# A change to a kernel

A Trainium2 kernel in Tile. Each change is traced through the code before it is run; then its result is given, and at the end why.

## The inputs

From the reference program:

~~~python
D_MODEL = 1024
BATCH = 1
SEQ = 1024
DEPTH = 1
GRID_W = 64
HEAD_DIM = 64
D_MIX = D_MODEL
C_WIDTH = D_MIX // 4
A_WIDTH = ((D_MIX - C_WIDTH) // 2 // HEAD_DIM) * HEAD_DIM
B_WIDTH = D_MIX - C_WIDTH - A_WIDTH
A_HEADS = A_WIDTH // HEAD_DIM
B_HEADS = B_WIDTH // HEAD_DIM
NA_KH = 8
NA_KW = 16
POOL_WINDOWS = (2, 4, 8, 16)
N_POOL_GROUPS = 4
POOL_CH = C_WIDTH // N_POOL_GROUPS
R_W = 32
R_A = 32
R_G = 64
DECAY_SCALE = math.exp(-0.5)
GN_EPS = 64e-5
IN_WIDTH = 3 * A_WIDTH + 3 * B_WIDTH + R_W + R_A + R_G + C_WIDTH
N_GROUPS = 4
EXPERTS_PER_GROUP = 8
N_EXPERTS = N_GROUPS * EXPERTS_PER_GROUP
TOP_K = 2
D_EXPERT = 512
MOE_BLOCK = 128
ALPHA = (2 * DEPTH) ** 0.25
BETA = (8 * DEPTH) ** -0.25
LN_EPS = 1e-5
NEG_INF = -1e30
kernel_name = "hybrid_natten_rwkv7_pool_hmoe_encoder"
~~~

The reference program's inputs, by name, type and shape:

~~~text
x: float32 [1, 1024, 1024]
c: float32 [1, 1024]
w_mod: float32 [1, 1024, 6144]
b_mod: float32 [1, 6144]
w_in: float32 [1, 1024, 2688]
na_rpb: float32 [1, 6, 15, 31]
rw_conv: float32 [1, 3, 1152]
rw_w0: float32 [1, 2, 384]
rw_w_up: float32 [1, 2, 32, 384]
rw_a0: float32 [1, 2, 384]
rw_a_up: float32 [1, 2, 32, 384]
rw_g_up: float32 [1, 64, 384]
rw_k_k: float32 [1, 384]
rw_k_a: float32 [1, 384]
rw_r_k: float32 [1, 6, 64]
rw_gn_gain: float32 [1, 384]
rw_gn_bias: float32 [1, 384]
pool_w: float32 [1, 4, 64, 64]
pool_scale: float32 [1, 256]
w_out: float32 [1, 1024, 1024]
ln1_gain: float32 [1, 1024]
ln1_bias: float32 [1, 1024]
ln2_gain: float32 [1, 1024]
ln2_bias: float32 [1, 1024]
moe_w_group: float32 [1, 1024, 4]
moe_b_group: float32 [1, 4]
moe_w_expert: float32 [1, 1024, 32]
moe_b_expert: float32 [1, 32]
moe_w_gate: float32 [1, 32, 1024, 512]
moe_w_up: float32 [1, 32, 1024, 512]
moe_w_down: float32 [1, 32, 512, 1024]
~~~

## The kernel

This version passes the check below. Parts that the changes do not touch are left out, as marked.

~~~python
import itertools
import math
from contextlib import ExitStack, nullcontext
import numpy as np
import concourse.bass as bass
import concourse.tile as tile
from concourse import mybir
F32 = mybir.dt.float32
F32R = mybir.dt.float32r
I32 = mybir.dt.int32
AF = mybir.ActivationFunctionType
OP = mybir.AluOpType
AX = mybir.AxisListType
PSUM = bass.MemoryType.PSUM
DRAM = bass.MemoryType.DRAM
D = 1024
S = 1024
# ... lines 18 to 24 left out
NB, NPRE, NX, NY, NP = 3, 3, 4, 3, 50
NEG = -1e30
_CONST_COLS = {}
def _consts():
# ... lines 29 to 91 left out
    add("ecol", np.stack([p, 4 * p, np.where(p < NPRE, p, 0), p >= NPRE, p == 0], axis=1))
    add("m3", np.broadcast_to((128 * np.arange(8)[:, None] + np.array([0, 32, 64])).reshape(1, 24), (128, 24)))
    add("before", np.broadcast_to(2 * np.arange(1, 16) + (3 - NPRE), (128, 15)))
# ... lines 95 to 107 left out
class Builder:
# ... lines 109 to 152 left out
    def load_w(self, wp, c0, to=None):
# ... lines 154 to 157 left out
        hi, lo = ((to or wp).tile([128, D], F32, name=n, bufs=3).bitcast(F32R).rearrange("p (k n) -> p k n", k=8)
# ... lines 159 to 180 left out
    def phase1(self):
# ... lines 182 to 185 left out
        self.wd = dt("wd", 2, 3, 128, 2, 1040)
# ... lines 187 to 189 left out
        with ExitStack() as ctx:
# ... lines 191 to 197 left out
            with pool("xs", 2, side="right") as xs:
# ... lines 199 to 209 left out
                for tt in range(8):
                    xt = (xs.tile([128, D], F32, name="xt", bufs=XTB) if tt < XTB else
                          wp.tile([128, D], F32, name=("w_h", "w_l")[tt % 2]))
# ... lines 213 to 343 left out
    def norm_rows(self, pool, src, sums, junk, dst, gain, bias, alone, out_sum):
        nc, n = self.nc, -1.0 / D
# ... lines 346 to 351 left out
        nc.scalar.activation(mv[:, 2:3], mv[:, 1:2], AF.Sqrt, bias=self.eps[:, 0:1], scale=1.0 / D)
# ... lines 353 to 382 left out
    def pool_branch(self, st, ps, g, h):
# ... lines 384 to 388 left out
        W = S + 16
        a = st.tile([128, W], F32, name="pa", bufs=1)
        b = st.tile([128, W], F32, name="pb", bufs=1)
        nc.vector.tensor_add(a[:, 1:W], h[:, 0:W - 1], h[:, 1:W])
        cur, other, lo, hi = a, b, 1, W
# ... lines 394 to 408 left out
        y = st.tile([128, W], F32, name="pa", bufs=1)[:, 0:S]
# ... lines 410 to 451 left out
    def lora(self, ps, lb):
        nc, C = self.nc, self.C
        for d in range(2):
# ... lines 455 to 462 left out
            for ct in range(3):
# ... lines 464 to 479 left out
                nc.sync.dma_start(self.wd[d, ct], wf)
# ... lines 481 to 490 left out
    def natten(self, hp, at, ps):
# ... lines 492 to 494 left out
        for h in range(2):
            src = bass.AP(tensor=self.rpbd.tensor, offset=self.rpbd.offset + (2 * hp + h) * 15 * 8192 + 63,
# ... lines 497 to 568 left out
    def rwkv_prep(self, hp, pp, ps, exact):
# ... lines 570 to 618 left out
        for d in range(2):
            incl = slice(1, 65) if d == 0 else slice(0, 64)
            excl = slice(0, 64) if d == 0 else slice(1, 65)
            for nh in range(2):
                ns = slice(512 * nh, 512 * nh + 512)
                wa = pp.tile([128, 2, 8, 65], F32, name="wa", bufs=2)
                nc.sync.dma_start(wa.rearrange("p a c j -> p a (c j)"), self.wd[d, hp][:, :, 520 * nh:520 * nh + 520])
# ... lines 626 to 684 left out
    def rwkv_solve(self, am, rp, first=False):
# ... lines 686 to 701 left out
        T = rp.tile([128, 32, 32], F32, name="T")
# ... lines 703 to 717 left out
    def rwkv_inverse(self, am, t, rp, tp, ps):
# ... lines 719 to 737 left out
        for g in range(4):
            lo, y1 = self.lo, self.y1
# ... lines 740 to 747 left out
            for h in range(2):
                for b in range(2):
                    nc.scalar.activation(y1[Q(h, b), :, Q(h, 1 - b)], py[Q(h, b), :, 0:32], AF.Copy, scale=-1.0)
            px = ps.tile([128, 4, 64], F32, name="g")
            for j in range(4):
                c = 4 * g + j
                nc.tensor.matmul(px[:, j], y1[:, j], te[:, c:c + 2].rearrange("p c s -> p (c s)"), start=True, stop=True)
# ... lines 755 to 758 left out
    def rwkv_scan(self, hp, am, tt, rp, ps, after, yp=None):
# ... lines 760 to 782 left out
        def direction(d):
            B, K = slice(64 * d, 64 * d + 64), slice(64 - 64 * d, 128 - 64 * d)
            at = lambda step: divmod(step if d == 0 else 15 - step, 4)
            def start(step):
                g, j = at(step)
# ... lines 788 to 790 left out
                for h in range(2):
                    nc.tensor.matmul(p[B, 0, H[h]], am[:, j, h, B], sv[:, j, H[h]], start=h == 0, stop=step == 0,
                                     skip_group_check=True)
                return p
            def output(step, p, S0):
                g, j = at(step)
# ... lines 797 to 814 left out
            for step in range(16):
                g, j = at(step)
                zr, sv, bt = group(d, g)
                if j == (2 if d == 0 else 1) and step < 12:
# ... lines 819 to 825 left out
                if S0 is not None and step < 15:
# ... lines 827 to 837 left out
                last = step, p, S0
                if step == 15:
# ... lines 840 to 842 left out
                pn = start(step + 1)
                yield
                sn = self.sn[d][step % 2]
# ... lines 846 to 852 left out
                yield "step"
            output(*last)
        def run():
# ... lines 856 to 858 left out
            while live:
                ends = 0
                for it in list(live):
# ... lines 862 to 865 left out
                    ends += got == "step"
# ... lines 867 to 904 left out
    def phase3_weights(self, p3, wp, mk):
        nc, I = self.nc, self.I
        self.wo = []
        for k in range(8):
            w = mk.tile([128, D], F32, name=("m_l", "m_h")[k % 2])
            r = 128 * (0, 1, 2, 3, 4, 6, 7, 5)[k]
            nc.sync.dma_start(w, I["w_out"][0, r:r + 128, :])
            self.wo.append(self.split(wp, w, [128, D], f"wo{k}", 1, (nc.gpsimd, nc.vector)[WOE[k]]))
        self.rows = p3.tile([128, 3, D], F32, name="rows")
        nc.sync.dma_start(self.rows[:, 2], self.rows_d[2])
        for i, nm in enumerate(("ln1_gain", "ln1_bias")):
            nc.sync.dma_start(self.rows[:, i], I[nm][0:1, :].to_broadcast([128, D]))
# ... lines 917 to 922 left out
    def phase3(self, p3, wo, mk, ps):
        nc, tc, I, C = self.nc, self.tc, self.I, self.C
        rows = self.rows
        with ExitStack() as ctx:
            def first(x, **k):
                p = ctx.enter_context(tc.tile_pool(name=f"w{x}", bufs=1, reuse_waits="tile", **k))
                w = p.tile([128, 3 * 4096 + x * D], F32, name=f"w{x}")
# ... lines 930 to 935 left out
            row1 = wk.tile([128, D], F32, name="row1", bufs=1)
            g1 = wk.tile([128, D], F32, name="g1", bufs=1)
            def load(tt):
                ts = slice(128 * tt, 128 * tt + 128)
                m = mk.tile([128, 7, 128], F32, name="m", bufs=MB)
                got = nc.sync.dma_start(m, self.mixd[:, :, ts].rearrange("k p t -> p k t")).ins
                t = wk.tile([128, D], F32, name="t", bufs=4)
                nc.sync.dma_start(t, I["x"][0, ts, :])
                if tt == 0:
                    nc.sync.dma_start(g1, self.rows_d[0])
                    nc.sync.dma_start(row1, self.rows_d[1])
                return m, t, got
            loaded = [load(tt) for tt in range(LA)]
            alone = lambda tt: tt >= ALONE
            def project(tt):
                if tt + LA < 8:
                    loaded.append(load(tt + LA))
                m, t, got = loaded[tt]
                mh, ml = (mk.tile([128, D], F32, name=n).bitcast(F32R).rearrange("p (k t) -> p k t", k=8)
# ... lines 955 to 976 left out
            def norms(tt, x1, sm, cum):
                ts = slice(128 * tt, 128 * tt + 128)
                u = wk.tile([128, D], F32, name="u", bufs=3)
# ... lines 980 to 1013 left out
    def route_tile(self, tt, pl, cum, wk, ps):
# ... lines 1015 to 1065 left out
        if cum is not None:
            new = tile(32, "cum")
            V.tensor_add(new, cum, A)
            return new
        return A
    def router(self, tc):
        nc, I = self.nc, self.I
        self.rtc = tc
        with ExitStack() as ctx:
            p = ctx.enter_context(tc.tile_pool(name="rt", bufs=1))
            ps = ctx.enter_context(tc.tile_pool(name="psr", bufs=2, space=PSUM))
            self.expert_load(2, (self.wg[2], self.wu[2], self.wd[2]), range(3))
            self.route(p, ps)
    def route(self, p, ps):
# ... lines 1080 to 1091 left out
        low = p.tile([1, NPRE], I32, name="low")
        for x in range(NPRE):
# ... lines 1094 to 1106 left out
        V.scalar_tensor_tensor(nB, C["kbase"], NPRE - 0.5, nB, op0=OP.is_gt, op1=OP.mult)
# ... lines 1108 to 1110 left out
        V.tensor_scalar(tot[:, 1:2], tot[:, 1:2], float(NPRE - 1), None, op0=OP.add)
# ... lines 1112 to 1116 left out
        V.tensor_scalar(col(5), col(3), 2.0, float(3 - NPRE) + 4096.0, op0=OP.mult, op1=OP.add)
# ... lines 1118 to 1142 left out
        V.tensor_scalar(w[E, 0:15], C["before"][E], col(1), None, op0=OP.is_le)
# ... lines 1144 to 1147 left out
        V.scalar_tensor_tensor(col(2), col(1), float(NPRE), col(2), op0=OP.add, op1=OP.add)
# ... lines 1149 to 1181 left out
        w3, ty, ex = T(24), T(8), T(8)
        V.tensor_scalar(w3[E], C["m3"][E], cnt[E, 32:33], None, op0=OP.is_lt)
        V.tensor_reduce(ty[E], w3[E].rearrange("p (a b) -> p a b", b=3), axis=AX.X, op=OP.add)
        V.tensor_scalar(ex[E], ty[E], 1.0, None, op0=OP.min)
        V.scalar_tensor_tensor(ty[E], ex[E], ec(1), ty[E], op0=OP.mult, op1=OP.add)
# ... lines 1187 to 1195 left out
        V.tensor_tensor(cl[:, 0:NPRE], cl[:, 0:NPRE], low, op=OP.max)
# ... lines 1197 to 1199 left out
        new = p.tile([1, NP], I32, name="new")
        V.tensor_tensor(new[:, 0:NP - NB], ce[:, NB:NP], ce[:, 0:NP - NB], op=OP.not_equal)
        V.tensor_tensor(cl[:, NB:NP], cl[:, NB:NP], new[:, 0:NP - NB], op=OP.mult)
# ... lines 1203 to 1222 left out
    def mixer(self, ctx, tc):
# ... lines 1224 to 1229 left out
        with pool("ps2", space=PSUM) as ps0:
            with ExitStack() as left:
# ... lines 1232 to 1234 left out
                with pool("ri", side="right") as ri, pool("at", side="right") as at:
                    self.lo = ri.tile([128, 4, 128], F32, name="lo")
                    self.y1 = ri.tile([128, 4, 128], F32, name="y1")
                    self.sn = [[rp.tile([128, 128], F32, name=f"sn{d}{i}") for i in range(2)] for d in range(2)]
                    for t in [self.lo, self.y1] + self.sn[0] + self.sn[1]:
# ... lines 1240 to 1262 left out
    def plan(self, am, ri, rp, ps, bank, fill):
# ... lines 1264 to 1277 left out
        for hp in range(3):
            y, scan = then
            for i, _ in enumerate(scan):
                if hp and i == OUT:
                    self.rwkv_out(*old, rp, ps, ri)
# ... lines 1283 to 1298 left out
            if hp < 2:
                old = hp, y
# ... lines 1301 to 1303 left out
    def experts(self):
# ... lines 1305 to 1308 left out
        wg, wu, wd = self.wg, self.wu, self.wd
        idx, code, ident, xg = self.idx, self.code, self.C["ident"], self.xg
        y = sb("m_y", [128, NY, D])
        g2 = sb("m_g2", [128, D])
# ... lines 1313 to 1317 left out
        of = [w[:, i] for w in (wd[0], wd[1]) for i in range(4)]
        xT = sb("m_xT", [128, 8, 128])
        sil = sb("m_sil", [128, 512])
        junk = wd[2][:, 0]
        h = sb("m_h", [128, 512])
        hT = sb("m_hT", [128, 512])
        pgu = [pt(f"m_pgu{i}") for i in range(2)]
        pT = [pt(f"m_pT{i}") for i in range(2)]
        ph = pt("m_ph")
        py = [pt(f"m_py{i}") for i in range(2)]
        sems = {}
        names = ["T0", "T1", "xT", "gu0", "gu1", "sil", "h", "ht", "hs", "y0", "y1", "e0", "e1", "late", "g2", "o"]
        names += [f"l{i}" for i in range(8)] + ["x1a", "x1b", "tail_pe", "tail_act", "tail_dve"]
        names += [f"{w}{b}" for w in "GUD" for b in range(NB)]
        names += [f"xg{b}" for b in range(NX)] + [f"sc{b}" for b in range(NY)]
        for n in names:
            sems[n] = ctx.enter_context(nc.semaphore("m_" + n))
        sem = sems.__getitem__
        W = [I["moe_w_gate"][0], I["moe_w_up"][0], I["moe_w_down"][0]]
        SIZES = ((3, 128), (2, 64), (1, 32))
        SURE = S * 2 // 128
        def size(e, g):
            return e.snap(e.value_load(code[0:1, g:g + 1], min_val=0, max_val=3))
        def if_any(e, c, g, f):
            if c is None:
                return
            if g < SURE:
                f()
            else:
                with e.If(c > 0):
                    f()
        def by_size(e, c, f):
            for v, t in SIZES:
                with e.If(c == v):
                    f(t)
        def go_on(e, g, new, end, step):
            if g + 1 < SURE:
                step(g + 1)
            elif g + 1 == NP:
                end()
            else:
                with e.If(new == 0):
                    end()
                with e.If(new > 0):
                    step(g + 1)
        def pipeline(e, rows, head, down, turn):
            def step(g, old, c):
                new = size(e, g + 1) if g + 1 < NP else None
                by_size(e, c, lambda t: head(g, t))
                if new is not None:
                    by_size(e, new, lambda t: rows(g + 1, t))
                if g and down:
                    by_size(e, old, lambda t: down(g - 1, t))
                if turn:
                    by_size(e, c, lambda t: turn(g, t))
                go_on(e, g, new, lambda: down and by_size(e, c, lambda t: down(g, t)), lambda k: step(k, c, new))
            c = size(e, 0)
            by_size(e, c, lambda t: rows(0, t))
            step(0, None, c)
        def wait(e, name, v):
            if v:
                e.wait_ge(sem(name), v)
        tail = self.tail_plan(sem, yall, x1a, of, ls, gain, bias, [(pgu[0], pgu[1]), tuple(pT), tuple(py)], junk)
        with nc.Block() as blk:
            @blk.sync
            def _(e):
                sent = []
                def load(dst, src, name, n, on=None):
                    if len(sent) >= 2:
                        e.wait_ge(*sent[-2])
                    e.dma_start(dst, src, cond=on).then_inc(sem(name), 16)
                    sent.append((sem(name), 16 * n))
                def finish(g):
                    for x in sent[-3:]:
                        e.wait_ge(*x)
                    wait(e, "T1", g + 1)
                    for i, n in enumerate(("ln2_gain", "ln2_bias")):
                        e.dma_start(self.late[:, i], I[n][0:1, :].to_broadcast([128, D])).then_inc(sem("late"), 16)
                    wait(e, "gu1", g - (g - 2) % NB + 1)
                    for i, w in enumerate((wg[2], wu[2])):
                        e.dma_start(w.rearrange("p (t k) n -> p t (k n)", k=2),
                                    self.x1d[512 * i:512 * i + 512, :].rearrange("(t p) d -> p t d", p=128)
                                    ).then_inc(sem("x1" + "ab"[i]), 16)
                    for k in range(g - NY + 1, g + 1):
                        wait(e, f"sc{k % NY}", 16 * (k // NY + 1))
# ... lines 1403 to 1428 stand in the diff
                e.wait_ge(sem("o"), 128)
            @blk.gpsimd
            def _(e):
                off = lambda a: bass.IndirectOffsetOnAxis(ap=a, axis=0)
                c = []
                def gather(g, c):
                    by_size(e, c, lambda t: e.indirect_dma_start(
                        out=xg[0:t, g % NX], out_offset=None, in_=self.u2d, in_offset=off(idx[0:t, g:g + 1]),
                        bounds_check=S - 1, oob_is_err=False).then_inc(sem(f"xg{g % NX}"), 16))
                def rows_out(g, c):
                    def send(t):
                        e.wait_ge(sem("e0"), g + 1)
                        e.wait_ge(sem("e1"), g + 1)
                        e.indirect_dma_start(
                            out=self.ys_d, out_offset=off(idx[0:t, NP + g:NP + g + 1]), in_=y[0:t, g % NY], in_offset=None,
                            bounds_check=2 * S + NPRE - 1, oob_is_err=False).then_inc(sem(f"sc{g % NY}"), 16)
                    by_size(e, c, send)
                def landed(g):
                    wait(e, f"sc{g % NY}", 16 * (g // NY + 1))
                def step(g, c):
                    rows_out(g, c[0])
                    if g + NX < NP:
                        c = c + [size(e, g + NX)]
                        def refill():
                            wait(e, "T1", g + 1)
                            gather(g + NX, c[NX])
                        if_any(e, c[NX], g + NX, refill)
                    go_on(e, g, c[1] if g + 1 < NP else None, lambda: [landed(k) for k in range(g - NY + 1, g + 1)],
                          lambda k: step(k, c[1:]))
                for g in range(NX):
                    c.append(size(e, g))
                    gather(g, c[g])
                step(0, c)
            @blk.tensor
            def _(e):
                mm = e.matmul
                def rows(g, t):
                    e.wait_ge(sem(f"xg{g % NX}"), 16 * (g // NX + 1))
                    for hf in range(2):
                        for j in range(4):
                            k = 4 * hf + j
                            i = e.transpose(pT[hf][:, t * j:t * j + t], xg[0:t, g % NX, k:D:8], ident[0:t, 0:t])
                        i.then_inc(sem(f"T{hf}"), 1)
                def parts(b, t):
                    return (((0, wu[b], 0), (64, wg[b], 0)) if t == 64 else
                            ((0, wu[b], 0), (32, wu[b], 256), (64, wg[b], 0), (96, wg[b], 256)))
                def head(g, t):
                    b, n = g % NB, g // NB + 1
                    e.wait_ge(sem("xT"), 2 * g + 2)
                    e.wait_ge(sem(f"G{b}"), 16 * n)
                    e.wait_ge(sem(f"U{b}"), 16 * n)
                    if t == 128:
                        for q in range(2):
                            for w, o in ((wg[b], 0), (wu[b], 256)):
                                for k in range(8):
                                    i = mm(pgu[q][:, o:o + 256], xT[:, k], w[:, k, 256 * q:256 * q + 256],
                                           start=k == 0, stop=k == 7)
                            i.then_inc(sem(f"gu{q}"), 1)
                    else:
                        n = 8 * t
                        e.sem_inc(sem("gu0"), 1)
                        for k in range(8):
                            for o, w, c in parts(b, t):
                                i = mm(pgu[0][o:o + t, 0:n], xT[:, k, 0:t], w[:, k, c:c + n], start=k == 0, stop=k == 7)
                        i.then_inc(sem("gu1"), 1)
                def turn(g, t):
                    e.wait_ge(sem("h"), 2 * g + 2)
                    n, r = (512, 128) if t == 128 else (8 * t, 64)
                    for j in range(n // 128):
                        i = e.transpose(ph[:, r * j:r * j + r], h[0:r, 128 * j:128 * j + 128], ident[0:r, 0:r])
                    i.then_inc(sem("ht"), 1)
                def down(g, t):
                    b = g % NB
                    e.wait_ge(sem("hs"), g + 1)
                    wait(e, "e0", g)
                    wait(e, "e1", g)
                    e.wait_ge(sem(f"D{b}"), 16 * (g // NB + 1))
                    if t == 128:
                        for f in range(4):
                            for nh in range(2):
                                i = mm(py[nh], hT[:, 128 * f:128 * f + 128], wd[b][:, f, 512 * nh:512 * nh + 512],
# ... lines 1510 to 1512 left out
                    else:
                        n = 8 * t
                        for a in range(64 // t):
                            for j in range(n // 128):
                                f = a * n // 128 + j
                                for o in range(0, 128, t):
                                    c = o // t * n
                                    i = mm(py[0][o:o + t, 0:n], hT[:, 64 * j + t * a:64 * j + t * a + t],
                                           wd[b][:, f, c:c + n], start=f == 0, stop=f == 3)
# ... lines 1522 to 1563 left out
            def _(e):
                def head(g, t):
                    wait(e, "ht", g)
# ... lines 1567 to 1578 left out
    def tail_plan(self, sem, yall, x1a, of, ls, gain, bias, banks, junk):
# ... lines 1580 to 1587 left out
        hs = [slice(0, 512), slice(512, D)]
# ... lines 1589 to 1610 left out
        def mean(tt):
            op("dve", "mean", tt, [("sum1", tt)], lambda e: e.tensor_scalar(
                col(tt, 12), col(tt, 0), col(tt, 1), -1.0 / D, op0=OP.add, op1=OP.mult))
# ... lines 1614 to 1619 left out
        def deviation(tt):
            op("act", "sq", tt, [("mean", tt)], lambda e: e.activation(junk, of[tt], AF.Square, bias=col(tt, 12),
                                                                      accum_out=col(tt, 13)))
            op("act", "sd", tt, [("sq", tt)], lambda e: e.activation(col(tt, 14), col(tt, 13), AF.Sqrt, bias=eps,
                                                                    scale=1.0 / D))
# ... lines 1625 to 1667 left out
def build(nc, I, out):
    dram = lambda n, shape, dt=F32: nc.dram_tensor(n, shape, dt, kind="Internal").ap()
    b = Builder(nc, I, out)
    b.x1d = dram("x1_s", (S, D))
    b.u2d = dram("u2_s", (S, D))
    b.ys_d = dram("ys_s", (2 * S + NPRE, D))
    b.rows_d = dram("rows_s", (4, 128, D))
# ... lines 1675 to 1685 left out
    with ExitStack() as ctx:
# ... lines 1687 to 1695 left out
        assert n >= NX * D
        b.xg = sbr("m_xg", [128, NX, D])
        sbr("gapr", [128, n - NX * D])
        assert at(sbr("hold1", [128, 12288])) == at(w1)
        b.wg, b.wu, b.wd = zip(*[b.expert_views(w[:, 0:12288].rearrange("p (i n) -> p i n", i=3))
# ... lines 1701 to 1707 left out
def kernel(**inputs):
# ... lines 1709 to 1712 left out
    for name in _INS + ["consts"]:
        a = _CONSTS if name == "consts" else np.ascontiguousarray(inputs[name])
        arrays[f"in_{name}_dram"] = a
        I[name] = nc.dram_tensor(f"in_{name}_dram", a.shape, mybir.dt.from_np(a.dtype), kind="ExternalInput").ap()
    out = nc.dram_tensor("out_0_dram", (1, S, D), F32, kind="ExternalOutput").ap()
# ... lines 1718 to 1720 left out
~~~

## The check

Each version is built for the chip and then run in the instruction-level simulator with its race detector on. The run must end, and the outputs must be finite and agree with the reference within bounds. A version can fail by a data race, a semaphore race, a deadlock, NaN or inf, wrong values, a read of memory that it has not written, or a refusal by the build. The simulator fills memory that was never written with NaN and refuses most reads of bytes that still belong to an earlier tile. Tile gives a tile its slot at its first write; tiles of one tag take their slots in the order in which the code first writes them, while other ready work may be reordered; a deadlock over slots is found when the kernel is built.

## Change 1, to the kernel above

~~~diff
--- before.py
+++ after.py
@@ -1403,26 +1403,39 @@
                     for tt in range(8):
                         e.dma_start(yall[tt], self.ys_d[256 * tt:256 * tt + 256, :].rearrange("(t j) n -> t j n", j=2)
                                     ).then_inc(sem(f"l{tt}"), 16)
-                def step(g):
+                def load_down(g, ex):
+                    if g < NPRE:
+                        e.sem_inc(sem(f"D{g}"), 16)
+                    else:
+                        wait(e, "y1", max(g - NB + 1, 0))
+                        load(wd[g % NB], W[2][bass.ds(ex[1], 1)].rearrange("o (j p) n -> p (o j) n", p=128),
+                             f"D{g % NB}", g // NB + 1, ex[0])
+                def step(g, old):
                     b, n = g % NB, g // NB + 1
                     new = size(e, g + 1) if SURE <= g + 1 < NP else None
+                    ex = None
                     if g < NPRE:
-                        for x in "GUD":
+                        for x in "GU":
                             e.sem_inc(sem(f"{x}{b}"), 16)
                     else:
                         on = e.snap(e.value_load(code[0:1, 2 * NP + g:2 * NP + g + 1], min_val=0, max_val=1)) > 0
                         ev = e.snap(e.value_load(code[0:1, NP + g:NP + g + 1], min_val=0, max_val=31))
+                        ex = on, ev
                         gu = lambda w: w[bass.ds(ev, 1)].rearrange("o (p k) n -> p (o k) n", k=8)
                         wait(e, "gu1", max(g - NB + 1, 0))
                         load(wg[b], gu(W[0]), f"G{b}", n, on)
                         load(wu[b], gu(W[1]), f"U{b}", n, on)
-                        wait(e, "y1", max(g - NB + 1, 0))
-                        load(wd[b], W[2][bass.ds(ev, 1)].rearrange("o (j p) n -> p (o j) n", p=128), f"D{b}", n, on)
+                    if g:
+                        load_down(g - 1, old)
                     m = len(sent)
-                    go_on(e, g, new, lambda: finish(g), step)
+                    def end():
+                        load_down(g, ex)
+                        finish(g)
+                        del sent[m:]
+                    go_on(e, g, new, end, lambda k: step(k, ex))
                     del sent[m:]
                 e.dma_start(g2, self.rows_d[3]).then_inc(sem("g2"), 16)
-                step(0)
+                step(0, None)
                 for tt in range(8):
                     e.wait_ge(*tail.at("add", tt))
                     e.dma_start(self.out[0, 128 * tt:128 * tt + 128, :], of[tt]).then_inc(sem("o"), 16)
~~~

### Trace

**Step 1. The hunk, line by line.**
- A new `load_down(g, ex)` holds the down-weight work. For `g < NPRE` it does `e.sem_inc(sem(f"D{g}"), 16)`. Otherwise it waits on `y1` and loads `wd[g % NB]`, with semaphore `D{g % NB}`.
- `step(g)` becomes `step(g, old)`. The pre-loaded branch now increments only G and U.
- `ex = on, ev` is kept and handed to the next step.
- The down load of block g-1 follows the gate and up loads of block g (`if g: load_down(g - 1, old)`).
- A new `end()` issues `load_down(g, ex)`, then `finish(g)`, then `del sent[m:]`.
- The first call becomes `step(0, None)`.

No tile, pool tag, PSUM bank or shape changes. The queue is the sync engine's; the constants are NB = NPRE = NY = 3, NX = 4, NP = 50 and SURE = 1024*2//128 = 16.

**Step 2. Is every D increment still issued once?**
- Step 0: G0, U0, no D.
- Step 1: G1, U1, then `load_down(0)`, so D0 = 16.
- Step 2: D1 = 16.
- Step 3: G and U loads of block 3, then D2 = 16.
- Step 4: G and U loads of block 4, then `load_down(3, old)` with block 3's pair, adding 16 to D0.
- A middle step, 20: G, U for slot 2, then D of block 19 into `wd[1]`, count 19//3+1 = 7.

The chain ends in `end()`, which issues D of the last block. At g = 49, `g + 1 == NP` calls `end()` directly. For g+1 < 16 `end` is never called, and step g+1 issues D of g. For g from 15 to 48 the two `If` arms are exclusive: `new == 0` runs D of g in `end`, and `new > 0` runs it in the nested step. Each path gives one increment per block.

**Step 3. Does `ex` carry the right block?** `ex = None` is reset in each step and set only for g >= 3. `lambda k: step(k, ex)` passes the current one. `load_down` touches `ex[1]` only for its own g >= NPRE, so the None values of g = 0, 1, 2 are never indexed. Both parts come from `e.snap(...)` on the sync engine, so the next step's `value_load` does not overwrite them. The language's rule is that a register becomes a lasting value through `snap()`. The use sits inside the nested `If`, which the defining step dominates. The compute engines' `pipeline` carries `old` and `c` in the same nested form. One pair lives one step longer, a small growth in registers.

**Step 4. The Python list `sent`.** `load` waits on `sent[-2]` before each transfer.
- Step 3: G3, U3, no wait.
- Step 4: G4 waits G3; U4 waits U3; D3 waits G4.
- Step 5: `sent` ends U4, D3; G5 waits U4; U5 waits D3; D4 waits G5.

`m` is taken after D of g-1. In the `new == 0` arm, `end` appends D of g and `del sent[m:]` removes it, so the `new > 0` arm is traced with a list that holds only what that path issued. Without that deletion the other arm would wait for a transfer it never issued; the line in `end` closes it.

**Step 5. Does `finish` still cover the last loads?** `sent[-3:]` used to be G, U, D of g. At the end it is now U of g, D of g-1, D of g. G of g has dropped out. D of g-1 was sent after `e.wait_ge(*sent[-2])`, and at that moment the list ended G, U of g, so the wait was on G of g with its full count. Each count is the full 16*n, which the Trainium skill's DMA page requires before data counts as landed. Nothing is left unwaited.

**Step 6. Can a D load overwrite weights still read?** Load of block g into `wd[g % 3]` waits `y1 >= g - 2`. For g = 3 that is 1, after down(0); for g = 19, 17, after down(16), the last reader of slot 1. The value goes by the block loaded, not by the step, so the delay does not weaken it. The line that increments `y1` is left out (1510 to 1512 and 1522 on); its meaning is unchanged. The gate and up guard, `gu1 >= g - 2`, is untouched.

**Step 7. Can two increments meet one D wait?** D0 takes 16 from `sem_inc` in step 1 and 16 from the load of block 3 in step 4. The latter waits `y1 >= 1`, and down(0) has passed `D0 >= 16` before it. For block 6 the wait `y1 >= 4` covers down(3), which waited for 32. So at most one increment of a D semaphore is outstanding. The throttle waits on G and U are ordered likewise by `gu1`.

**Step 8. Deadlock over the new order?** The tensor queue runs, in step s: head(s), rows(s+1), down(s-1), turn(s).
- head(s) needs G, U of s, which sync issues after `gu1 >= s-2`, that is head(s-3).
- down(s-1) needs D of s-1, issued after `y1 >= s-3`, that is down(s-4), which runs in tensor step s-3.

Sync in step s therefore depends only on tensor steps up to s-3. First trips: head(3) needs head(0); down(2) needs D2, issued right after U3 in step 3; down(3) needs down(0).

On gpsimd, `rows_out(g)` needs e0 and e1 after down(g), in tensor step g+1. The refill of g+4 is needed by rows(g+4) in tensor step g+3, later. No cycle.

At the end, down(g) needs D of g. `end` issues it before `finish`, whose `sc` waits need down(g)'s result. The reverse order would hang; the printed order does not. Before it, `load_down(g)` waits only for down(g-3).

**Step 9. The tail's use of the same buffers.** `of` lies in `wd[0]`, `wd[1]`, and `junk` in `wd[2]`. The last three D transfers land before down(g), down(g-1), down(g-2) read them, and `finish` issues the `l` loads after the `sc` waits, hence after these. The x1 loads into `wg[2]`, `wu[2]` keep their `gu1` wait. The ordering inside `tail_plan` is left out and not altered.

**Step 10. Build matters.** The access pattern of the down load, its dtype and its `cond=` are as before; `cond=ex[0]` is the same expression. Recursion gains one lambda frame per level, about 50 frames, well below Python's usual limit.

**Step 11. Weighing.** No fault was found. The riskiest new access is the final down load, made inside `end`: it needs its slot free, and `wait(e, "y1", max(g - NB + 1, 0))` closes that, while its place before `finish(g)` closes the hang. The remaining doubt is register handling of the longer-lived pair. The forecast is that the version will pass.

Verdict before the run: it passes the check (chance of passing: 91 in 100).

### Result

The version passed the check. It also gave the right result on a Trainium2 chip.

## Why change 1 passed

A near version deadlocked:

~~~text
DeadlockException: Deadlock detected!
simulate(): machine quiescent with 44 timeline(s) still parked — deadlock:
  core 0 I-11495: parked on SemWait { wait: SyncWait { sync_type: semaphore, id: 135, ant_name: Some("m_D0"), wait_mode: sem_ge_imm, wait_value: Some(96), wait_reg: None }, receive_overhead_ns: 0 }
  core 0 I-15131: parked on SemWait { wait: SyncWait { sync_type: semaphore, id: 111, ant_name: Some("m_e0"), wait_mode: sem_ge_imm, wait_value: Some(16), wait_reg: None }, receive_overhead_ns: 8 }
[cut]
~~~

From that version to this one:

~~~diff
--- before.py
+++ after.py
@@ -1432,4 +1432,5 @@
                         load_down(g, ex)
                         finish(g)
+                        del sent[m:]
                     go_on(e, g, new, end, lambda k: step(k, ex))
                     del sent[m:]
~~~

The easiest place to break is the Python list `sent` where `go_on` traces two exclusive arms. From g = 15 it runs `with e.If(new == 0): end()` and then `with e.If(new > 0): step(g + 1)`. Both arms are built, so `end()` appends D of block 15 to `sent` although only one arm executes. `del sent[m:]` inside `end` removes it before the other arm is traced.

The near version lacks that line. Its `new > 0` arm starts with a list ending D of 14, D of 15. The load of `wg[1]` waits on D of 14, which was issued. The load of `wu[1]` then finds D of 15 at `sent[-2]`: slot 15 % 3 = 0, value 16 * (15 // 3 + 1) = 96. On this arm `load_down(15)` stands behind that very load, so the sync engine waits for its own later instruction.

The message agrees: `m_D0` at 96. The other line, `m_e0` at 16, fits `rows_out(15)` with `e.wait_ge(sem("e0"), g + 1)`, starved because down(15) cannot run. It prints no engine names, so the sync engine is the likely owner of I-11495. Tensor's own D0 wait for block 15 comes after head(16), which needs the blocked U load. The rule comes from the code; the near version on a chip is not run.

The trace in hindsight. The forecast was right. Step 4 decided it, and gave the near version's fault in advance. Its words "a transfer it never issued" are false: the `new > 0` arm does issue D of 15, through `load_down(g - 1, old)`, but behind the wait. Step 8's "waits only for down(g-3)" is false too: `load` also waits on `sent[-2]`, there U of g.

Step 11 named the final down load as riskiest, with its `y1` wait and its place before `finish(g)`; the near run points to the list deletion instead. Steps 6 and 7 rested on `y1` increments that are left out. The pass settles the doubt over the longer-lived register pair for these inputs, and the chip run gave the right result.

To carry over. When a load moves into a branch body, and a Python list kept while tracing chooses later waits, check that entries appended for one runtime arm are removed before the exclusive arm is traced.
